# A change to a kernel

A Trainium2 kernel in Tile. Each change is traced through the code before it is run; then its result is given, and at the end why.

## The inputs

From the reference program:

~~~python
D_MODEL = 1024
BATCH = 1
SEQ = 1024
DEPTH = 1
HEAD_DIM = 64
BLOCK = 128
RMS_EPS = 1e-6
SUBLN_EPS = 1e-5
A_HEADS = 4
A_QK = A_HEADS * 2 * HEAD_DIM
A_WIDTH = A_HEADS * 2 * HEAD_DIM
B_HEADS = 8
B_KV_HEADS = 2
B_GROUP = B_HEADS // B_KV_HEADS
B_WIDTH = B_HEADS * HEAD_DIM
B_KV = B_KV_HEADS * HEAD_DIM
WINDOW = 128
C_HEADS = 8
C_WIDTH = C_HEADS * HEAD_DIM
N_BRANCH = 3
SPLITS = (A_QK, A_QK, A_WIDTH, A_WIDTH,
          B_WIDTH, B_KV, B_KV, B_WIDTH,
          C_WIDTH, C_WIDTH, C_WIDTH, C_HEADS, C_WIDTH,
          N_BRANCH * D_MODEL)
D_IN = sum(SPLITS)
kernel_name = "hybrid_diff_swa_fox_gated_block"
_drawn_inputs = setup_inputs
def setup_inputs(seed: int = 0) -> dict:
    key = jax.random.key(seed)
    ks = jax.random.split(key, 16)
    f32 = jnp.float32
    nrm = lambda k, shape: jax.random.normal(k, shape, dtype=f32)
    return {
        "x": nrm(ks[0], (BATCH, SEQ, D_MODEL)),
        "norm_gain": 1.0 + 0.05 * nrm(ks[1], (DEPTH, D_MODEL)),
        "w_in": nrm(ks[2], (DEPTH, D_MODEL, D_IN)) * D_MODEL ** -0.5,
        "b_forget": 0.1 * nrm(ks[3], (DEPTH, C_HEADS)),
        "lambda_q1": 0.1 * nrm(ks[4], (DEPTH, HEAD_DIM)),
        "lambda_k1": 0.1 * nrm(ks[5], (DEPTH, HEAD_DIM)),
        "lambda_q2": 0.1 * nrm(ks[6], (DEPTH, HEAD_DIM)),
        "lambda_k2": 0.1 * nrm(ks[7], (DEPTH, HEAD_DIM)),
        "subln_gain": 1.0 + 0.05 * nrm(ks[8], (DEPTH, 2 * HEAD_DIM)),
        "sinks": 0.5 * nrm(ks[9], (DEPTH, B_HEADS)),
        "w_up_a": nrm(ks[10], (DEPTH, A_WIDTH, D_MODEL)) * A_WIDTH ** -0.5,
        "w_up_b": nrm(ks[11], (DEPTH, B_WIDTH, D_MODEL)) * B_WIDTH ** -0.5,
        "w_up_c": nrm(ks[12], (DEPTH, C_WIDTH, D_MODEL)) * C_WIDTH ** -0.5,
        "w_o": nrm(ks[13], (DEPTH, D_MODEL, D_MODEL)) * D_MODEL ** -0.5,
        "final_gain": 1.0 + 0.05 * nrm(ks[14], (D_MODEL,)),
    }
def setup_inputs(seed=0):
    import zlib
    import numpy as np
    out = dict(_drawn_inputs(seed))
    spreads = {}
    factors = {'b_forget': 5.764,
     'lambda_k1': 7.219,
     'lambda_q2': 7.594,
     'lambda_k2': 2.919,
     'subln_gain': 4.479,
     'sinks': 8.0}
    for name, (base, spread) in spreads.items():
        noise = np.random.default_rng([zlib.crc32(name.encode()), seed]).standard_normal(out[name].shape)
        drawn = base * np.exp(spread * noise) if base else spread * noise
        out[name] = __import__('jax').numpy.asarray(drawn.astype(out[name].dtype))
    for name, factor in factors.items():
        out[name] = (out[name] * factor).astype(out[name].dtype)
    return out
~~~

## The kernel

This version passes the check below. Parts that the changes do not touch are left out, as marked.

~~~python
import math
from contextlib import ExitStack
import concourse.bass as bass
import concourse.tile as tile
from concourse import mybir
from concourse.masks import make_identity
from concourse._compat import with_exitstack
F32 = mybir.dt.float32
F32R = mybir.dt.float32r
AF = mybir.ActivationFunctionType
ALU = mybir.AluOpType
PSUM = bass.MemoryType.PSUM
DRAM = bass.MemoryType.DRAM
P = 128
S = 1024
D = 1024
NK = D // P
NB = S // P
NEG = -1.0e30
RMS_EPS = 1e-6
QA, KA, VA, GA = 0, 512, 1024, 1536
QB, KB, VB, GB = 2048, 2560, 2688, 2816
QC, KC, VC, FC, GC = 3328, 3840, 4352, 4864, 4872
GM = 5384
SCALE = 0.125
SLOPES_A = [2.0 ** (-2 * (h + 1)) for h in range(4)]
SLOPES_B = [2.0 ** (-(h + 1)) for h in range(8)]
LAM_INIT = 0.8 - 0.6 * math.exp(0.0)
NST, NW, NSF = 5, 4, 4
NE, NF, NQK = 6, 3, 16
BP, BS, BT, BY = 2, 2, 2, 2
LAG, AHEAD, TVLAG = 2, 3, 1
NROW = 6
DIRECT = [(0, d) for d in range(8)] + [(2, d) for d in (6, 7, 4, 5, 2, 3, 0, 1)]
NLAST, GPART, NY, NSUM = 6, 2, 5, 8.0
GATE_AT = {"b": (0, 1, 2, 3, 4, 4, 5, 5), "c": (1, 1, 2, 2, 3, 4, 5, 5)}
FILL_END, FILL_Z = 8, 1.5
FILL_0, FILL_B, FILL_C, FILL_A = 28, 0.8, 0.6, 0.75
NPW, UPAHEAD, WARM = 3, 2, 14
UPS = [(br, d) for br in "bca" for d in range(NK)]
WO_AT = {5 + 2 * n: (m, t) for n, (m, t) in enumerate((m, t) for m in ((0, 0), 3, 2, (1, 0)) for t in range(2))}
WO_I = {(0, 0): 0, (1, 0): 1, (1, 1): 2, 1: 3, 2: 4, 3: 5, 4: 6}
@with_exitstack
def hybrid_block_kernel(ctx, tc, x, norm_gain, w_in, b_forget, lambda_q1, lambda_k1, lambda_q2, lambda_k2,
# ... lines 45 to 47 left out
    out = out[0]
    norm_gain = norm_gain[0]
    w_in = w_in[0].rearrange("(kt p) e -> p kt e", p=P)
    w_o = w_o[0]
    w_up = {"a": w_up_a[0], "b": w_up_b[0], "c": w_up_c[0]}
    const = ctx.enter_context(tc.tile_pool(name="const", bufs=1))
    hp_ = ctx.enter_context(tc.tile_pool(name="hp", bufs=1))
    wp = ctx.enter_context(tc.tile_pool(name="wp", bufs=NW))
    small = ctx.enter_context(tc.tile_pool(name="small", bufs=4))
    dram = ctx.enter_context(tc.tile_pool(name="dram", bufs=1, space=DRAM))
    vd = dram.tile([S, 9, 2 * P], F32, name="vd")
    qd = dram.tile([2, 21 * P, S], F32, name="qd")
    cd = dram.tile([8, S], F32, name="cd")
    yd = {b: dram.tile([512, S], F32, name=f"yd_{b}") for b in "abc"}
    gmd = dram.tile([3, NK, P, S], F32, name="gmd")
    sgd = dram.tile([3, 4, P, S], F32, name="sgd")
    ssd = dram.tile([4, S], F32, name="ssd")
    rd = dram.tile([32, P], F32, name="rd")
    wod = dram.tile([7, 2, P, 4, 512], F32, name="wod")
    ident = const.tile([P, P], F32, name="ident")
    make_identity(nc, ident)
    A = 0.5 ** (1 / 3)
    eps_t = const.tile([P, 1], F32, name="eps_t")
    nc.vector.memset(eps_t, RMS_EPS / (A * A))
    def rstd_of(ss):
        s = small.tile([P, 1], F32, name="rx_s")
        nc.scalar.activation(s, ss, AF.Sqrt, bias=eps_t, scale=1.0 / (D * A * A))
        v = small.tile([P, 1], F32, name="rx_v")
        nc.vector.tensor_scalar(out=v, in0=ss, scalar1=-1.0 / D, scalar2=-RMS_EPS, op0=ALU.mult, op1=ALU.add)
        r = small.tile([P, 1], F32, name="rx_r")
        nc.vector.reciprocal(r, s)
        t = small.tile([P, 1], F32, name="rx_t")
        nc.vector.tensor_scalar(out=t, in0=r, scalar1=r, scalar2=v, op0=ALU.mult, op1=ALU.mult)
        nc.vector.scalar_tensor_tensor(t, t, 3.0 * A * A, r, ALU.add, ALU.mult)
        return t
    def split(src, hi, lo, act=False, eng=nc.gpsimd):
        if act:
            nc.scalar.copy(hi, src)
        else:
            nc.gpsimd.tensor_scalar(out=hi, in0=src, scalar1=1.0, scalar2=1.0, op0=ALU.mult, op1=ALU.mult)
        return eng.tensor_tensor(lo, src, hi.bitcast(F32), ALU.subtract)
    def mm3(ps, w, r, start=True, stop=True, n=4):
        for k in range(n):
            nc.tensor.matmul(ps, w[0][:, k, :], r[0][:, k, :], start=start and k == 0, stop=False)
            nc.tensor.matmul(ps, w[0][:, k, :], r[1][:, k, :], start=False, stop=False)
            nc.tensor.matmul(ps, w[1][:, k, :], r[0][:, k, :], start=False, stop=stop and k == n - 1)
    hb = {}
    for i in range(2):
        for j in range(2):
            hb[i, j] = [hp_.tile([P, 4, 512], F32R, name=f"h{i}{j}{t}", tag="h", bufs=8) for t in "hl"]
    sink_bc = const.tile([P, 8], F32, name="sink_bc")
    nsink = const.tile([P, 8], F32, name="nsink")
    bf_bc = const.tile([P, 8], F32, name="bf_bc")
    nlam = const.tile([P, 1], F32, name="nlam")
    qscale_b = const.tile([P, 4], F32, name="qscale_b")
    for h in range(8):
        nc.vector.memset(qscale_b[64 * (h % 2):64 * (h % 2) + 64, h // 2:h // 2 + 1], SCALE / SLOPES_B[h])
    lf = const.tile([P, NB, 8], F32, name="lf")
    ugains = const.tile([P, 1], F32, name="ugains")
    dens = const.tile([P, 32], F32, name="dens")
    ones = const.tile([P, 2], F32R, name="ones")
    nc.vector.memset(ones.bitcast(F32), 1.0)
    nc.scalar.activation(nlam, ones[:, 0:1].bitcast(F32), AF.Sqrt)
    behind = [None]
    def load_st(src):
        st = wp.tile([P, 4, P], F32, name="w_st", bufs=NST)
        behind[0] = nc.sync.dma_start(st, src)
        return st
    def load_half(col0, i):
        return load_st(w_in[:, 4 * i:4 * i + 4, col0:col0 + P])
    def operand(st, act=False):
        wh = wp.tile([P, 4, P], F32R, name="w_hi", bufs=NW)
        wl = wp.tile([P, 4, P], F32R, name="w_lo", bufs=NW)
        split(st, wh, wl, act)
        return wh, wl
    def direct_tile(col0, psum, act=False):
        w = [operand(load_half(col0, i), act) for i in range(2)]
        for c in range(2):
            ps = psum()
            mm3(ps, w[0], hb[0, c], stop=False)
            mm3(ps, w[1], hb[1, c], start=False)
            yield c, ps
    def strassen(a1, a2, b, psum, s_tile, u_tile, plus=None, act=True, early=False):
        (a11, a12), (a21, a22) = a1, a2
        def comb(x, y, op):
            t = s_tile()
            nc.vector.tensor_tensor(t, x, y, op)
            return t
# ... lines 136 to 173 left out
        mm3(q, operand(a22, act), b[4])
        if plus is not None:
            nc.vector.tensor_tensor(u3, u3, plus, ALU.add)
        nc.vector.tensor_tensor(u3, u3, q, ALU.subtract)
        yield 1, 0, u3
    v_cols = ([(VB, 128), (VC, 256)], [(VA, 128), (VC + 256, 256)], [(VA + 128, 128), (VA + 256, 256)])
    with tc.tile_pool(name="blk", bufs=8) as blk, \
            tc.tile_pool(name="ps_t", bufs=3, space=PSUM) as ps_t, \
            tc.tile_pool(name="ps_m", bufs=5, space=PSUM) as ps_m:
        def psum1():
            return ps_m.tile([P, 512], F32, name="pm")
        with tc.tile_pool(name="xp", bufs=2) as xp:
            last = {}
            def load_x(sb):
                xt = xp.tile([P, D], F32, name="xt", bufs=3)
                nc.sync.dma_start(xt, x[sb * P:(sb + 1) * P, :])
                return xt
            def prep(sb, xt):
                hr = xp.tile([P, D], F32, name="hr", bufs=3)
                ss = small.tile([P, 1], F32, name="ss")
                nc.scalar.activation(hr, xt, AF.Square, accum_out=ss)
                rstd = rstd_of(ss)
                j, o = divmod(sb, 4)
                for i in range(2):
                    cols = slice(i * 512, i * 512 + 512)
                    nc.vector.scalar_tensor_tensor(hr[:, cols], xt[:, cols], rstd, gain[:, cols], ALU.mult, ALU.mult)
                    pt = ps_t.tile([P, 4, P], F32, name="pt")
                    for k in range(4):
                        nc.tensor.transpose(pt[:, k, :], hr[:, (4 * i + k) * P:(4 * i + k + 1) * P], ident)
                    hs = hb[i, j][0][:, :, o * P:(o + 1) * P]
                    ls = hb[i, j][1][:, :, o * P:(o + 1) * P]
                    nc.scalar.copy(hs, pt)
                    last["dve"] = nc.vector.tensor_tensor(ls, pt, hs.bitcast(F32), ALU.subtract)
            def t_part(o, ms):
                sl = slice(o * P, o * P + P)
                def tmp():
                    return xp.tile([P, 4, P], F32, name="ts", tag="ts", bufs=6)
                def whole(pair, eng):
                    r = tmp()
                    eng.tensor_tensor(r, pair[0][:, :, sl].bitcast(F32), pair[1][:, :, sl].bitcast(F32), ALU.add)
                    return r
                def diff(a, b, eng):
                    r = tmp()
                    eng.tensor_tensor(r, a, b, ALU.subtract)
                    return r
                def put(m, r, eng):
                    hi, lo = (t[:, :, sl] for t in tb[m])
                    nc.scalar.copy(hi, r)
                    eng.tensor_tensor(lo, r, hi.bitcast(F32), ALU.subtract)
                v, g = nc.vector, nc.gpsimd
                if 2 in ms:
                    r12 = whole(hb[0, 1], v)
                    r22 = whole(hb[1, 1], v)
                    put(3, diff(r22, r12, v), g)
                    t1 = diff(r12, whole(hb[0, 0], g), v)
                    put(2, diff(r22, t1, v), g)
                else:
                    r2 = whole(tb[2], v)
                    put(1, diff(whole(hb[1, 1], g), r2, v), g)
                    put(4, diff(r2, whole(hb[1, 0], g), v), v)
            def load_vw(ch, dma=nc.sync):
                n = 392 if ch == 0 else 384
                w = []
                if ch == 0:
                    fc = xp.tile([P, 8, 8], F32, name="fc", bufs=1)
                for i in range(2):
                    wh = blk.tile([P, 4, n], F32R, name=f"vw_h{ch}{i}", tag="blk", padded_shape=[P, 4, 512])
                    wl = blk.tile([P, 4, n], F32R, name=f"vw_l{ch}{i}", tag="blk", padded_shape=[P, 4, 512])
                    (c0, n0), (c1, n1) = v_cols[ch]
                    for k0, nk, o, c, cn in ((0, 4, 0, c0, n0), (0, 2, n0, c1, n1), (2, 2, n0, c1, n1)):
                        ws = wp.tile([P, nk, cn], F32, name=f"vw_s{ch}", tag="w_st", bufs=NST)
                        dma.dma_start(ws, w_in[:, 4 * i + k0:4 * i + k0 + nk, c:c + cn])
                        last["lo"] = split(ws, wh[:, k0:k0 + nk, o:o + cn], wl[:, k0:k0 + nk, o:o + cn], True)
                    w.append((wh, wl))
                if ch == 0:
                    nc.sync.dma_start(fc, w_in[:, :, FC:FC + 8])
                    for i in range(2):
                        split(fc[:, 4 * i:4 * i + 4, :], w[i][0][:, :, 384:392], w[i][1][:, :, 384:392], True)
                return w, n
            def v_block(ch, w, n, sb):
                j, o = divmod(sb, 4)
                pv = psum1()
                for i in range(2):
                    for k in range(4):
                        a_hi, a_lo = (hb[i, j][t][:, k, o * P:(o + 1) * P] for t in range(2))
                        f, l = i == 0 and k == 0, i == 1 and k == 3
                        nc.tensor.matmul(pv[:, :n], a_hi, w[i][0][:, k, :], start=f, stop=False)
                        nc.tensor.matmul(pv[:, :n], a_hi, w[i][1][:, k, :], start=False, stop=False)
                        nc.tensor.matmul(pv[:, :n], a_lo, w[i][0][:, k, :], start=False, stop=l)
                vt = xp.tile([P, 3, 2 * P], F32R, name="vt")
                for a, u0, nu, wd in (((0, 0, 3, 64),), ((128, 0, 2, 64), (0, 2, 1, 128)), ((0, 0, 3, 128),))[ch]:
                    src = pv[:, a:a + P * nu].rearrange("p (g e) -> p g e", e=wd)
                    dst = vt[:, u0:u0 + nu, :].rearrange("p u (g t e) -> p (u g) t e", t=2, e=wd)
                    nc.scalar.copy(dst[:, :, 0, :], src)
                    nc.vector.tensor_tensor(dst[:, :, 1, :], src, dst[:, :, 0, :].bitcast(F32), ALU.subtract)
                if ch == 0:
                    nc.vector.tensor_tensor(lf[:, sb, :], pv[:, 384:392], bf_bc, ALU.add)
                nc.sync.dma_start(vd[sb * P:(sb + 1) * P, 3 * ch:3 * ch + 3, :], vt.bitcast(F32))
            def late_consts():
                nc.sync.dma_start(sink_bc, sinks[0].partition_broadcast(P))
                nc.vector.tensor_scalar_mul(nsink, sink_bc, -1.0)
                nc.sync.dma_start(bf_bc, b_forget[0].partition_broadcast(P))
                nc.sync.dma_start(ugains, subln_gain[0].unsqueeze(1))
                nc.vector.tensor_scalar_mul(ugains, ugains, 1.0 - LAM_INIT)
            def forget():
                lf2 = lf.rearrange("p a b -> p (a b)")
                az = xp.tile([P, 64], F32, name="az", bufs=1)
                nc.vector.scalar_tensor_tensor(az, lf2, -1.0, lf2, ALU.mult, ALU.min)
                ez = xp.tile([P, 64], F32, name="ez", bufs=1)
                nc.scalar.activation(ez, az, AF.Exp)
                u = xp.tile([P, 64], F32, name="u1", bufs=1)
                nc.vector.tensor_scalar_add(u, ez, 1.0)
                lu = xp.tile([P, 64], F32, name="lu", bufs=1)
                nc.scalar.activation(lu, u, AF.Ln)
                nc.vector.tensor_scalar_add(u, u, -1.0)
                zr = xp.tile([P, 64], F32, name="zr", bufs=1)
# ... lines 290 to 296 left out
                lfT, cT = (xp.tile([P, S], F32, name=f"fg{t}", tag="hr", bufs=3)[:8, :] for t in range(2))
                for half in range(2):
                    pt = ps_t.tile([P, 4, P], F32, name="ptc", tag="pt")
                    for j in range(4):
                        nc.tensor.transpose(pt[:8, j, :], lf[:, half * 4 + j, :], ident)
                    nc.vector.tensor_copy(lfT[:, half * 512:half * 512 + 512], pt[:8].rearrange("p a b -> p (a b)"))
                nc.vector.tensor_tensor_scan(out=cT, data0=lfT, data1=lfT, initial=0.0, op0=ALU.add, op1=ALU.min)
                nc.sync.dma_start(cd, cT)
            def lambdas():
                lam = xp.tile([P, 6, 64], F32, name="lam", tag="hr", bufs=3, padded_shape=[P, 16, 64])
                lam_t, lam_e = lam[:, 4, :2], lam[:, 5, :2]
                for j, v in enumerate((lambda_q1, lambda_k1, lambda_q2, lambda_k2)):
                    nc.sync.dma_start(lam[:, j, :], v[0].partition_broadcast(P))
                for j in range(2):
                    nc.vector.tensor_tensor_reduce(out=lam[:, 2 * j, :], in0=lam[:, 2 * j, :], in1=lam[:, 2 * j + 1, :],
                                                   op0=ALU.mult, op1=ALU.add, scale=1.0, scalar=0.0,
                                                   accum_out=lam_t[:, j:j + 1])
                nc.scalar.activation(lam_e, lam_t, AF.Exp)
                nc.vector.tensor_tensor(nlam, lam_e[:, 1:2], lam_e[:, 0:1], ALU.subtract)
                nc.vector.tensor_scalar_add(nlam, nlam, -LAM_INIT)
            warm = xp.tile([P, 512], F32R, name="warm", tag="vt", bufs=2, padded_shape=[P, 768])
            nc.gpsimd.memset(warm.bitcast(F32), 1.0)
            pw = psum1()
            for n in range(WARM):
                nc.tensor.matmul(pw, warm[:, :P], warm, start=True, stop=True)
            order = [0, 4, 1, 5, 2, 6, 3, 7]
            gain = xp.tile([P, D], F32, name="gain", bufs=1)
            nc.scalar.dma_start(gain, norm_gain.partition_broadcast(P))
            xts = {sb: load_x(sb) for sb in order[:2]}
            w0 = load_vw(0)
            for sb in order[2:]:
                xts[sb] = load_x(sb)
            late_consts()
            prep(0, xts[0])
            prep(4, xts[4])
            for n, sb in enumerate(order):
                v_block(0, *w0, sb)
                if n + 2 < NB:
                    prep(order[n + 2], xts[order[n + 2]])
            w0 = load_vw(1)
            for sb in range(NB):
                v_block(1, *w0, sb)
                if sb == 1:
                    lambdas()
                if sb == 3:
                    forget()
            w0 = load_vw(2)
            tb = {}
            for m in (2, 3):
                tb[m] = [blk.tile([P, 4, 512], F32R, name=f"t{m}{t}", tag="blk") for t in range(2)]
            for sb in range(NB):
                v_block(2, *w0, sb)
                if sb % 2:
                    with tc.issue_after(last["dve"].ins), tc.issue_after(last["lo"].ins):
                        t_part(sb // 2, (2, 3))
            for m in (1, 4):
                tb[m] = [blk.tile([P, 4, 512], F32R, name=f"t{m}{t}", tag="blk") for t in range(2)]
            for o in range(4):
                t_part(o, (1, 4))
        with tc.tile_pool(name="qkp", bufs=2, reuse_waits="tile") as qkp:
            def spill(row, scale, c, src):
                hi = qkp.tile([P, 512], F32R, name="qk_hi", bufs=3)
                lo = qkp.tile([P, 512], F32R, name="qk_lo", bufs=3)
                if isinstance(scale, float):
                    nc.scalar.activation(hi, src, AF.Copy, scale=scale)
                else:
                    nc.scalar.activation(hi, src, AF.Identity, scale=scale)
                nc.vector.scalar_tensor_tensor(lo, src, scale, hi.bitcast(F32), ALU.mult, ALU.subtract)
                for t, v in enumerate((hi, lo)):
                    nc.sync.dma_start(qd[t, row * P:row * P + P, c * 512:c * 512 + 512], v.bitcast(F32))
            for c, ps in direct_tile(KB, psum1, True):
                spill(20, 1.0, c, ps)
            def silu(row):
                def put(c, src):
                    sg = qkp.tile([P, 512], F32, name="sg", tag="qk_hi", bufs=3)
                    nc.scalar.activation(sg, src, AF.Sigmoid)
                    nc.vector.tensor_tensor(sg, src, sg, ALU.mult)
                    nc.sync.dma_start(sgd[row // 4, row % 4, :, c * 512:c * 512 + 512], sg)
                return put
            def sigm(bi, d):
                def put(c, src):
                    sg = qkp.tile([P, 512], F32, name="sg", tag="qk_hi", bufs=3)
                    nc.scalar.activation(sg, src, AF.Sigmoid)
                    nc.sync.dma_start(gmd[bi, d, :, c * 512:c * 512 + 512], sg)
                return put
            def qk(row, scale):
                return lambda c, src: spill(row, scale, c, src)
            tb.update(hb)
            def put(dst, k, src):
                hi, lo = (qkp.tile([P, 512], F32R, name=f"pw{t}", tag="pw", bufs=NPW) for t in "hl")
                split(src, hi, lo, True)
                for t, v in enumerate((hi, lo)):
                    nc.sync.dma_start(dst[t, :, k, :], v.bitcast(F32))
            def prepare():
                for k in range(4):
                    bs = []
                    for i in range(2):
                        for c in range(2):
                            t = qkp.tile([P, 512], F32, name="ws", bufs=4)
                            r0 = (4 * i + k) * P
                            with tc.issue_after(behind[0].ins):
                                nc.sync.dma_start(t, w_o[r0:r0 + P, c * 512:c * 512 + 512])
                            bs.append(t)
# ... lines 400 to 425 left out
            tiles += [(QB + t * P, qk(16 + t, qscale_b[:, t:t + 1])) for t in range(4)]
            for bi, col in enumerate((GA, GB, GC)):
                tiles += [(col + t * P, silu(4 * bi + t)) for t in range(4)]
            tiles += [(GM + (bi * NK + d) * P, sigm(bi, d)) for bi in (0, 2, 1) for d in range(NK)
                      if (bi, d) not in DIRECT]
            for n in range(0, len(tiles), 2):
# ... lines 432 to 434 left out
                for j, c, src in strassen(*[[load_half(tiles[n + j][0], i) for i in range(2)] for j in range(2)], tb, psum1,
                                          lambda: qkp.tile([P, 4, P], F32, name="w_sf", bufs=NSF),
                                          lambda: qkp.tile([P, 512], F32, name="u", bufs=6)):
                    tiles[n + j][1](c, src)
                    if n >= 2 and j == c:
                        next(prep_, None)
                first.close()
            for _ in prep_:
                pass
    cur = {}
    def fillers():
        for tiles, halves in ([([t], (1, 0)) for t in DIRECT[:-NLAST]] + [(DIRECT[-NLAST:], (1,)), (DIRECT[-NLAST:], (0,))]):
            for bi, d in tiles:
                w = [operand(load_half(GM + bi * D + d * P, i)) for i in range(2)]
                for c in halves:
                    ps = cur["psum"]()
                    for i in range(2):
                        for k in range(4):
                            f, l = i == 0 and k == 0, i == 1 and k == 3
                            r = hb[i, c]
                            nc.tensor.matmul(ps, w[i][0][:, k, :], r[0][:, k, :], start=f, stop=False)
                            nc.tensor.matmul(ps, w[i][0][:, k, :], r[1][:, k, :], start=False, stop=False)
                            nc.tensor.matmul(ps, w[i][1][:, k, :], r[0][:, k, :], start=False, stop=l)
                            if l:
                                pool, tg, nb = cur["row"]
                                gr = pool.tile([P, 512], F32, name="gr", tag=tg, bufs=nb)
# ... lines 461 to 467 left out
    def gate_tiles(br):
        yg[br] = [[hp_.tile([P, 4, 512], F32R, name=f"yg_{br}{c}{t}", tag="h", bufs=8) for t in range(2)]
                  for c in range(2)]
    def gate_load(br, t, c):
        sl = slice(c * 512, c * 512 + 512)
        srcs = [yd[br][t * P:t * P + P, sl], sgd["abc".index(br), t, :, sl]]
        if br == "a":
            srcs.append(rd[t * NB + 4 * c:t * NB + 4 * c + 4, :].rearrange("a b -> (a b)").partition_broadcast(P))
        ts = []
        for n, src in enumerate(srcs):
            pool, tg, nb = cur["row"] if n == 0 else (wp, "w_st", NST)
            ts.append(pool.tile([P, 512], F32, name="gate", tag=tg, bufs=nb))
            nc.sync.dma_start(ts[n], src)
        return ts
    def gate(br, t, c, ts):
        yt = ts[0]
        if br == "a":
            nc.vector.scalar_tensor_tensor(yt, yt, ugains, ts[2], ALU.mult, ALU.mult)
        nc.vector.tensor_tensor(yt, yt, ts[1], ALU.mult)
        split(yt, yg[br][c][0][:, t, :], yg[br][c][1][:, t, :], True, nc.vector)
    def gate_steps(br):
        ts = {}
        def load(n):
            ts[n] = gate_load(br, n % 4, n // 4)
        return [(lambda n=n: load(n), lambda n=n: gate(br, n % 4, n // 4, ts[n])) for n in range(8)]
    with tc.tile_pool(name="at", bufs=2, reuse_waits="tile") as at, \
            tc.tile_pool(name="ps_p", bufs=BP, space=PSUM, reuse_waits="tile") as ps_p, \
            tc.tile_pool(name="ps_s", bufs=BS, space=PSUM, reuse_waits="tile") as ps_s, \
            tc.tile_pool(name="ps_t2", bufs=BT, space=PSUM, reuse_waits="tile") as ps_t2, \
            tc.tile_pool(name="ps_y", bufs=BY, space=PSUM, reuse_waits="tile") as ps_y, \
            tc.manual_schedule(engines={mybir.EngineType.PE}):
        def psum2():
            return ps_p.tile([P, 512], F32, name="pj")
        cur["psum"] = psum2
        cur["row"] = at, "y_st", NY
        owed = [0.0]
        left = [16 * len(DIRECT)]
        cur["keep"] = FILL_END
        def fill(n):
            owed[0] += n
            while owed[0] >= 1:
                owed[0] -= 1
                if left[0] > cur["keep"]:
                    left[0] -= 1
                    next(filler)
        def load_rows(row, m, parts):
            r = slice(row * P + 64 * m, row * P + 64 * m + 64)
            ts = [None, None]
            for c in (1, 0):
                ts[c] = at.tile([P, 512], F32R, name="qk", tag="qk", bufs=NQK)
                for d, t in enumerate(parts):
                    nc.sync.dma_start(ts[c][64 * d:64 * d + 64, :].bitcast(F32), qd[t, r, c * 512:c * 512 + 512])
            return ts
        def load_q(row, m):
            return load_rows(row, m, (0, 1))
        def load_k(row, m):
            return [load_rows(row, m, (t, t)) for t in range(2)]
        def load_v(unit):
            v = at.tile([P, NB, 2 * P], F32R, name="v")
            nc.sync.dma_start(v.bitcast(F32), vd[:, unit, :].rearrange("(kb p) e -> p kb e", p=P))
            return v
        def scores(xq, kk, i, k0, n):
            ps = ps_s.tile([P, 512], F32, name="sc")
            q = xq[i // 4][:, (i % 4) * P:(i % 4) * P + P]
            c, o = divmod(k0, 512)
            n = max(n, 256)
            for t in range(2):
                nc.tensor.matmul(ps[:, :n], q, kk[t][c][:, o:o + n], start=t == 0, stop=t == 1)
            return ps
        def s_cost(n):
            return 2 * max(n, 256) / 2400
        def softmax_rows(xq, kk, i, cuts, bias, scale, tag, done):
            L = P * (i + 1)
            st_ = {"m": None}
            def chunk(k0, n, last):
                ps = scores(xq(), kk(), i, k0, n)
                if k0 == 0:
                    st_["e"] = at.tile([P, S], F32, name="e_" + tag, tag="f" if tag == "a2" else "e",
                                       bufs=NF if tag == "a2" else NE)
                e = st_["e"]
                m2 = small.tile([P, 1], F32, name="m")
                m = st_["m"]
                nc.vector.tensor_tensor_reduce(out=e[:, k0:k0 + n], in0=ps[:, :n], in1=bias(k0, n), op0=ALU.add,
                                               op1=ALU.min, scale=-scale, scalar=1.0e30 if m is None else m,
                                               accum_out=m2)
                st_["m"] = m2
                if last:
                    den = small.tile([P, 1], F32, name="den")
                    nc.scalar.activation(e[:, :L], e[:, :L], AF.Exp, bias=m2, scale=-1.0, accum_out=den)
                    r = small.tile([P, 1], F32, name="r")
                    nc.vector.reciprocal(r, den)
                    done(e, r, den)
            ends = cuts[1:] + [L]
            return [(s_cost(z - a), lambda a=a, z=z: chunk(a, z - a, z == L)) for a, z in zip(cuts, ends)]
        def normalise(e, r):
            nc.gpsimd.tensor_scalar(out=e, in0=e, scalar1=r, scalar2=1.0, op0=ALU.mult, op1=ALU.mult)
        ptz = [at.tile([P, 2, 512], F32R, name=f"ptz{j}", bufs=1) for j in range(2)]
# ... lines 565 to 567 left out
        def transposed(srcs, a=0):
            tp = ps_t2.tile([P, 512], F32, name="tp")
            for o, blk_ in srcs:
                nc.tensor.transpose(tp[:, o:o + P], blk_, ident)
            if a:
                nz[0] += 1
                pt = ptz[nz[0] % 2]
            else:
                pt = at.tile([P, 2, 512], F32R, name="pt", bufs=2)
            nc.scalar.copy(pt[:, 0, a:], tp[:, a:])
            nc.vector.tensor_tensor(pt[:, 1, a:], tp[:, a:], pt[:, 0, a:].bitcast(F32), ALU.subtract)
            return pt
        def pv_pair(g, w, lhs, nmm, done):
            st_ = {}
            ta, va = [], []
            for t in range(g + 1):
                last = t == g
                order = [2 * t + 1, 2 * t] if last else [2 * t, 2 * t + 1]
                def tr(t=t, last=last, order=order):
                    srcs = []
                    for j, kb in enumerate(order):
                        if kb <= 2 * g:
                            srcs.append((256 * j, w[2 * g][:, kb * P:kb * P + P]))
                        srcs.append((256 * j + P, w[2 * g + 1][:, kb * P:kb * P + P]))
                    st_[t] = transposed(srcs, P if last else 0)
                def pv(t=t, last=last, order=order):
                    if t == 0:
                        st_["y"] = ps_y.tile([P, 512], F32, name="y")
                    y = st_["y"]
                    mms = [(lt, st_[t][:, part, 256 * j:256 * j + 256]) for j, kb in enumerate(order)
                           for lt, part in lhs(kb)]
                    for n, (l_, r_) in enumerate(mms):
                        nc.tensor.matmul(y[:, :256], l_, r_, start=t == 0 and n == 0, stop=last and n == len(mms) - 1)
                    if last:
                        done(y)
                ta.append((0.44, tr))
                va.append((0.107 * 2 * nmm, pv))
            return ta, va
        def store_y64(y, n, dst):
            t = at.tile([64, 512], F32, name="y_lo", tag="y_st", bufs=NY)
            nc.scalar.copy(t[:, :n], y[64:128, :n])
            nc.vector.tensor_tensor(t[:, :n], y[0:64, :n], t[:, :n], ALU.add)
            nc.sync.dma_start(dst, t[:, :n] if len(dst.shape) == 2 else t[:, :n].rearrange("p (a b) -> p a b", b=P))
        posA = at.tile([P, S], F32, name="posA", bufs=1)
        nc.gpsimd.iota(posA, [[1, S]], base=-896, channel_multiplier=-1, allow_small_or_imprecise_dtypes=True)
        nc.gpsimd.affine_select(out=posA, in_=posA, pattern=[[-1, S]], compare_op=ALU.is_ge, fill=NEG, base=896,
                                channel_multiplier=1)
        posB = at.tile([P, 2 * P], F32, name="posB", bufs=1)
# ... lines 616 to 620 left out
        def part_b(u, kv, i):
            W = P if i == 0 else 2 * P
            nblk = W // P
            st_ = {}
            def score(hh):
                h = 4 * kv + hh
                if hh == 0:
                    st_["m"] = small.tile([P, 4], F32, name="m4")
                    st_["d"] = small.tile([P, 4], F32, name="d4")
                    st_["e"] = [at.tile([P, 2, 2 * P], F32, name="eb", tag="e", bufs=NE, padded_shape=[P, 2, 512])
                                for _ in range(2)]
                    st_["es"] = []
                m4, d4 = st_["m"], st_["d"]
                k0 = max(i - 1, 0) * P
                ps = ps_s.tile([P, 512], F32, name="sc")
                q = u["q"][hh][i // 4][:, (i % 4) * P:(i % 4) * P + P]
                for t in range(2):
                    nc.tensor.matmul(ps[:, :2 * P], q, u["k"][t][:, k0:k0 + 2 * P], start=t == 0, stop=t == 1)
                e = st_["e"][hh // 2][:, hh % 2, :W]
                nc.vector.tensor_tensor_reduce(out=e, in0=ps[:, :W], in1=posB[:, 2 * P - W:], op0=ALU.add,
# ... lines 641 to 644 left out
                if hh == 3:
                    s4 = small.tile([P, 4], F32, name="s4")
# ... lines 647 to 649 left out
                    r4 = small.tile([P, 4], F32, name="r4")
# ... lines 651 to 653 left out
            def tr(b):
                st_[b] = transposed([(hh * P, st_["es"][hh][:, b * P:b * P + P]) for hh in range(4)])
            def pv(b):
                if b == 0:
                    st_["y"] = ps_y.tile([P, 512], F32, name="y")
                lt = vb["v"][:, i - nblk + 1 + b, P * kv:P * kv + P]
                for part in range(2):
                    nc.tensor.matmul(st_["y"], lt, st_[b][:, part, :], start=b == 0 and part == 0,
                                     stop=b == nblk - 1 and part == 1)
                if b == nblk - 1:
                    store_y64(st_["y"], 512,
                              yd["b"].rearrange("(h e) s -> e h s", e=64)[:, 4 * kv:4 * kv + 4, i * P:(i + 1) * P])
            return ([(0.22, lambda hh=hh: score(hh)) for hh in range(4)], [(0.44, lambda b=b: tr(b)) for b in range(nblk)],
                    [(0.43, lambda b=b: pv(b)) for b in range(nblk)], lambda: None)
        def part_c(u, hp, hh, g):
            h = 2 * hp + hh
            q0 = 2 * g * P
            L = q0 + 2 * P
            st_ = {}
            w = {}
            def prep():
                if "ck" not in u:
                    u["ck"] = at.tile([P, S], F32, name="ck", tag="f", bufs=NF)
                    nc.sync.dma_start(u["ck"], cd[h].partition_broadcast(P))
                ck = u["ck"]
                dk = st_["dk"] = at.tile([P, S], F32, name="dk", tag="f", bufs=NF)
                nc.gpsimd.tensor_scalar(out=dk[:, :L], in0=ck[:, :L], scalar1=-1.0, scalar2=ck[:, q0:q0 + 1],
                                        op0=ALU.mult, op1=ALU.add)
                nc.gpsimd.affine_select(out=dk[:, L - P:L], in_=dk[:, L - P:L], pattern=[[-1, P]],
                                        compare_op=ALU.is_ge, fill=NEG, base=0, channel_multiplier=1)
            def done(i, e, r):
                n = P * (i + 1)
                normalise(e[:, :n], r)
                w[i] = e
                if i == 2 * g + 1:
                    dk = st_["dk"]
                    nc.gpsimd.affine_select(out=dk[:, q0:q0 + P], in_=dk[:, q0:q0 + P], pattern=[[-1, P]],
                                            compare_op=ALU.is_ge, fill=NEG, base=0, channel_multiplier=1)
            sa = []
            for i in (2 * g + 1, 2 * g):
                sa += softmax_rows(lambda: u["q"], lambda: u["k"], i, [0] if i < 4 else [0, 512],
                                   lambda k0, n: st_["dk"][:, k0:k0 + n], 1.0, "c", lambda e, r, d, i=i: done(i, e, r))
            def lhs(kb):
                lt = u["v"][:, kb, P * hh:P * hh + P]
                return [(lt, 0), (lt, 1)]
            ta, va = pv_pair(g, w, lhs, 2, lambda y: store_y64(y, 256, yd["c"][h * 64:h * 64 + 64,
                                                                               g * 256:g * 256 + 256]))
            return sa, ta, va, prep
        def part_a(u, h, g):
            w = {}
            es = {}
            def done(m, i, e, r, den):
                es[m, i] = e, r, den
                if m:
                    L = P * (i + 1)
                    (e1, r1, d1), (e2, r2, _) = es[0, i], es[1, i]
                    nc.vector.scalar_tensor_tensor(r2, r2, nlam, d1, ALU.mult, ALU.mult)
                    nc.vector.tensor_copy(dens[:, h * NB + i:h * NB + i + 1], d1)
                    nc.scalar.activation(e2[:, :L], e2[:, :L], AF.Identity, scale=r2)
                    nc.gpsimd.tensor_tensor(e1[:, :L], e1[:, :L], e2[:, :L], ALU.add)
                    w[i] = e1
            sa = []
            for i in (2 * g, 2 * g + 1):
                L = P * (i + 1)
                for m in range(2):
                    sa += softmax_rows(lambda m=m: u["q"][m], lambda m=m: u["k"][m], i, [0] if i < 4 else [0, 512],
                                       lambda k0, n, L=L: posA[:, S - L + k0:S - L + k0 + n], SLOPES_A[h],
                                       "a%d" % (m + 1), lambda e, r, d, m=m, i=i: done(m, i, e, r, d))
            def lhs(kb):
                v = u["v"]
                return [(v[:, kb, 0:P], 0), (v[:, kb, 0:P], 1), (v[:, kb, P:2 * P], 0)]
            def store(y):
                ya = at.tile([P, 512], F32, name="ya", tag="y_st", bufs=NY)
# ... lines 727 to 729 left out
                y2 = at.tile([P, 2, 256], F32R, name="y2", tag="y_st", bufs=NY)
                nc.gpsimd.tensor_tensor(ya[:, 256:], ya[:, :256], ya[:, :256], ALU.mult)
                split(ya[:, 256:], y2[:, 0, :], y2[:, 1, :], True)
                def sums():
                    pn = cur["psum"]()
                    for t in range(2):
                        nc.tensor.matmul(pn[:2, :256], ones, y2[:, t, :], start=t == 0, stop=t == 1)
                    nc.scalar.copy(ya[:1, :256], pn[:1, :256])
                    nc.sync.dma_start(ssd[h:h + 1, cols], ya[:1, :256])
                after(NSUM, sums)
            ta, va = pv_pair(g, w, lhs, 3, store)
            return sa, ta, va, lambda: None
        vb = {}
        def load_b(u, kv):
            if kv == 0:
                vb["v"] = load_v(0)
            r = slice(20 * P + 64 * kv, 20 * P + 64 * kv + 64)
            u["k"] = []
            for t in range(2):
                tg = ("e", NE) if kv and t else ("f", NF)
                k = at.tile([P, S], F32R, name=f"kb{kv}{t}", tag=tg[0], bufs=tg[1])
                for d in range(2):
                    nc.sync.dma_start(k[64 * d:64 * d + 64, :].bitcast(F32), qd[t, r, :])
                u["k"].append(k)
            u["q"] = [load_q(16 + 2 * kv + t, m) for t in range(2) for m in range(2)]
        vc = {}
        def load_c(u, hp, hh):
            if hh == 0:
                vc[hp] = load_v(1 + hp)
            u["v"] = vc[hp]
            u["q"] = load_q(hp, hh)
            u["k"] = load_k(4 + hp, hh)
        def load_a(u, h):
            u["v"] = load_v(5 + h)
            u["q"], u["k"] = [None, None], [None, None]
            for m in range(2):
                u["q"][m] = load_q(8 + h, m)
                u["k"][m] = load_k(12 + h, m)
        parts = []
        for kv in range(2):
            u = {}
            parts += [((lambda u=u, kv=kv: load_b(u, kv)) if i == 0 else None, "b", part_b(u, kv, i)) for i in range(NB)]
        for hp in range(4):
            for hh in range(2):
                u = {}
                parts += [((lambda u=u, hp=hp, hh=hh: load_c(u, hp, hh)) if g == 3 else None, "c", part_c(u, hp, hh, g))
                          for g in (3, 2, 1, 0)]
        for h in range(4):
            u = {}
            parts += [((lambda u=u, h=h: load_a(u, h)) if g == 3 else None, "a", part_a(u, h, g)) for g in (3, 2, 1, 0)]
        rate = {"b": FILL_B, "c": FILL_C, "a": FILL_A}
        pending_v = []
# ... lines 782 to 785 left out
        def after(t, f):
            later.append((clock[0] + t, f))
        def tick(c):
            clock[0] += c
            for e in list(later):
                if e[0] <= clock[0]:
                    later.remove(e)
                    e[1]()
        gq = [gb[0][0]] + [f for n in range(8) for f in ([gb[n + 1][0]] if n < 7 else []) + [gb[n][1]]]
        for n in range(len(parts) + LAG):
            if "free" in cur:
                if "b" not in yg:
# ... lines 798 to 800 left out
                del gq[:GPART]
            while ahead < min(n + AHEAD + 1, len(parts)):
                if parts[ahead][0]:
                    parts[ahead][0]()
                if ahead >= len(parts):
                    break
                ahead += 1
            if n == 0:
                fill(FILL_0)
                parts[0][2][3]()
            if n + 1 < len(parts):
                parts[n + 1][2][3]()
            sa = list(parts[n][2][0]) if n < len(parts) else []
            tv = []
            if n >= LAG:
                _, ta, va, _ = parts[n - LAG][2]
                for t, v in zip(ta, va):
                    tv.append(t)
                    pending_v.append(v)
                    if len(pending_v) > TVLAG:
                        tv.append(pending_v.pop(0))
            if n == len(parts) + LAG - 1:
                tv += pending_v
            kind = parts[min(n, len(parts) - 1)][1]
            cs, ct = sum(c for c, _ in sa), sum(c for c, _ in tv)
            ps_, pt_ = 0.0, 0.0
            while sa or tv:
                if sa and (not tv or (ps_ + 0.5 * sa[0][0]) * ct <= (pt_ + 0.5 * tv[0][0]) * cs):
                    c, f = sa.pop(0)
                    ps_ += c
# ... lines 831 to 842 left out
    with tc.tile_pool(name="st", bufs=2, reuse_waits="tile") as st, \
            tc.tile_pool(name="ps_3", bufs=8, space=PSUM, reuse_waits="tile") as ps_3:
        def psum3():
            return ps_3.tile([P, 512], F32, name="p3")
        def row_tile(src):
            t = st.tile([P, 512], F32, name="row", bufs=NROW)
            nc.sync.dma_start(t, src)
            return t
        def block(pool, n, tg, nb):
            return [pool.tile([P, 4, 512], F32R, name=f"{n}{t}", tag=tg, bufs=nb) for t in range(2)]
        cur["psum"] = psum3
        cur["row"] = st, "row", NROW
        mt = st.tile([P, NK, S], F32, name="mt", bufs=1)
        def norm_rstd():
            pn = psum3()
            nc.tensor.transpose(pn[:32, :P], dens, ident)
            d = st.tile([32, P], F32, name="n_d", bufs=1)
            nc.vector.tensor_copy(d, pn[:32, :P])
            v = st.tile([32, P], F32, name="n_v", bufs=1)
# ... lines 862 to 864 left out
            s = st.tile([32, P], F32, name="n_s", bufs=1)
# ... lines 866 to 873 left out
        def load_up(n):
            br, d = UPS[n]
            upt[n] = wp.tile([P, 4, P], F32, name="w_st", bufs=NST)
            upt[n, "dma"] = nc.sync.dma_start(upt[n], w_up[br].rearrange("(kt p) d -> p kt d", p=P)[:, :, d * P:d * P + P])
# ... lines 878 to 894 left out
        def load_wo(m, t, behind):
            if t == 0:
                pool, tg = (hp_, "h") if m in ((1, 1), 1, 4) else (st, "wo")
                wo[m] = block(pool, "wo", tg, 8)
            with tc.issue_after(behind.ins):
                nc.sync.dma_start(wo[m][t].bitcast(F32), wod[WO_I[m], t])
# ... lines 901 to 907 left out
        fg = [st.tile([P, 512], F32, name="fg", bufs=2) for _ in range(2)]
# ... lines 909 to 932 left out
        for sb in range(NB // 2):
            pair = (sb, sb + 4)
            halves = [[mt[:, 4 * i:4 * i + 4, s * P:s * P + P] for i in range(2)] for s in pair]
            xs = hp_.tile([P, 4, 512], F32, name="xs", tag="h", bufs=8)
            for j, s in enumerate(pair):
                nc.sync.dma_start(xs[:, 2 * j:2 * j + 2, :], x[s * P:s * P + P, :].rearrange("p (c e) -> p c e", c=2))
            ss2 = [small.tile([P, 2], F32, name="ss2") for _ in pair]
            seen = [0, 0]
            res = {}
            for j, c, u in strassen(*halves, wo, psum3,
                                    lambda: wp.tile([P, 4, P], F32, name="w_sf", tag="w_st", bufs=NST),
                                    lambda: st.tile([P, 512], F32, name="u", tag="row", bufs=NROW), xs[:, 2, :],
# ... lines 945 to 952 left out
                if seen[j] == 2:
                    ss = small.tile([P, 1], F32, name="ss")
# ... lines 955 to 960 left out
_INS = ['x', 'norm_gain', 'w_in', 'b_forget', 'lambda_q1', 'lambda_k1', 'lambda_q2', 'lambda_k2', 'subln_gain', 'sinks',
        'w_up_a', 'w_up_b', 'w_up_c', 'w_o', 'final_gain']
_OUTS = [((1, 1024, 1024), 'float32')]
def kernel(**inputs):
# ... lines 965 to 971 left out
    for name in _INS:
        a = _np.ascontiguousarray(inputs[name])
        arrays[f"in_{name}_dram"] = a
        args.append(nc.dram_tensor(f"in_{name}_dram", a.shape, _mybir.dt.from_np(a.dtype), kind="ExternalInput").ap())
    for i, (shape, dtype) in enumerate(_OUTS):
        dt = _mybir.dt.from_np(_np.dtype(dtype))
        args.append(nc.dram_tensor(f"out_{i}_dram", shape, dt, kind="ExternalOutput").ap())
# ... lines 979 to 984 left out
~~~

## The check

Each version is built for the chip and then run in the instruction-level simulator with its race detector on. The run must end, and the outputs must be finite and agree with the reference within bounds. A version can fail by a data race, a semaphore race, a deadlock, NaN or inf, wrong values, a read of memory that it has not written, or a refusal by the build. The simulator fills memory that was never written with NaN and refuses most reads of bytes that still belong to an earlier tile. Tile gives a tile its slot at its first write; tiles of one tag take their slots in the order in which the code first writes them, while other ready work may be reordered; a deadlock over slots is found when the kernel is built.

## Change 1, to the kernel above

~~~diff
--- before.py
+++ after.py
@@ -231,18 +231,20 @@
                     r2 = whole(tb[2], v)
                     put(1, diff(whole(hb[1, 1], g), r2, v), g)
                     put(4, diff(r2, whole(hb[1, 0], g), v), v)
-            def load_vw(ch, dma=nc.sync):
+            def load_vw(ch, mid=lambda: None):
                 n = 392 if ch == 0 else 384
                 w = []
                 if ch == 0:
                     fc = xp.tile([P, 8, 8], F32, name="fc", bufs=1)
                 for i in range(2):
+                    if i:
+                        mid()
                     wh = blk.tile([P, 4, n], F32R, name=f"vw_h{ch}{i}", tag="blk", padded_shape=[P, 4, 512])
                     wl = blk.tile([P, 4, n], F32R, name=f"vw_l{ch}{i}", tag="blk", padded_shape=[P, 4, 512])
                     (c0, n0), (c1, n1) = v_cols[ch]
                     for k0, nk, o, c, cn in ((0, 4, 0, c0, n0), (0, 2, n0, c1, n1), (2, 2, n0, c1, n1)):
                         ws = wp.tile([P, nk, cn], F32, name=f"vw_s{ch}", tag="w_st", bufs=NST)
-                        dma.dma_start(ws, w_in[:, 4 * i + k0:4 * i + k0 + nk, c:c + cn])
+                        nc.sync.dma_start(ws, w_in[:, 4 * i + k0:4 * i + k0 + nk, c:c + cn])
                         last["lo"] = split(ws, wh[:, k0:k0 + nk, o:o + cn], wl[:, k0:k0 + nk, o:o + cn], True)
                     w.append((wh, wl))
                 if ch == 0:
@@ -250,16 +252,15 @@
                     for i in range(2):
                         split(fc[:, 4 * i:4 * i + 4, :], w[i][0][:, :, 384:392], w[i][1][:, :, 384:392], True)
                 return w, n
-            def v_block(ch, w, n, sb):
+            def v_block(ch, w, n, sb, turns=((0, 0), (0, 1), (1, 0)), whole=False):
                 j, o = divmod(sb, 4)
                 pv = psum1()
-                for i in range(2):
-                    for k in range(4):
-                        a_hi, a_lo = (hb[i, j][t][:, k, o * P:(o + 1) * P] for t in range(2))
-                        f, l = i == 0 and k == 0, i == 1 and k == 3
-                        nc.tensor.matmul(pv[:, :n], a_hi, w[i][0][:, k, :], start=f, stop=False)
-                        nc.tensor.matmul(pv[:, :n], a_hi, w[i][1][:, k, :], start=False, stop=False)
-                        nc.tensor.matmul(pv[:, :n], a_lo, w[i][0][:, k, :], start=False, stop=l)
+                mms = [(i, k, t) for i in range(2) for k in range(4) for t in turns]
+                if whole:
+                    mms.sort(key=lambda e: turns.index(e[2]))
+                for m, (i, k, (a, b)) in enumerate(mms):
+                    nc.tensor.matmul(pv[:, :n], hb[i, j][a][:, k, o * P:(o + 1) * P], w[i][b][:, k, :], start=m == 0,
+                                     stop=m == len(mms) - 1)
                 vt = xp.tile([P, 3, 2 * P], F32R, name="vt")
                 for a, u0, nu, wd in (((0, 0, 3, 64),), ((128, 0, 2, 64), (0, 2, 1, 128)), ((0, 0, 3, 128),))[ch]:
                     src = pv[:, a:a + P * nu].rearrange("p (g e) -> p g e", e=wd)
@@ -320,19 +321,20 @@
             for n in range(WARM):
                 nc.tensor.matmul(pw, warm[:, :P], warm, start=True, stop=True)
             order = [0, 4, 1, 5, 2, 6, 3, 7]
+            xts = {0: load_x(0)}
             gain = xp.tile([P, D], F32, name="gain", bufs=1)
-            nc.scalar.dma_start(gain, norm_gain.partition_broadcast(P))
-            xts = {sb: load_x(sb) for sb in order[:2]}
-            w0 = load_vw(0)
+            nc.sync.dma_start(gain, norm_gain.partition_broadcast(P))
+            w0 = load_vw(0, lambda: xts.update({4: load_x(4)}))
             for sb in order[2:]:
                 xts[sb] = load_x(sb)
+            with tc.high_priority():
+                prep(0, xts[0])
             late_consts()
-            prep(0, xts[0])
-            prep(4, xts[4])
             for n, sb in enumerate(order):
-                v_block(0, *w0, sb)
-                if n + 2 < NB:
-                    prep(order[n + 2], xts[order[n + 2]])
+                v_block(0, *w0, sb, ((0, 0), (1, 0), (0, 1)), n < 3)
+                for m in range(1, 3) if n == 0 else (n + 2,):
+                    if m < NB:
+                        prep(order[m], xts[order[m]])
             w0 = load_vw(1)
             for sb in range(NB):
                 v_block(1, *w0, sb)
~~~

### Trace

1. The hunks in order.
   - `load_vw`: the `dma` parameter is replaced by `mid`, called at `i == 1`; staging DMAs (tag `w_st`, 5 slots) are fixed to `nc.sync`.
   - `v_block`: the nested matmul loops become a list `mms` driven by `turns` and `whole`; it touches one `pm` bank, `hb` and `w`.
   - Startup: `load_x(0)` now precedes `gain`, `gain` loads on sync, and `load_x(4)` runs inside `load_vw(0)`. `prep(0)` goes under `tc.high_priority()` ahead of `late_consts()`.
   - Main loop: `prep(4)` moves behind `v_block(0, *w0, 0)`, and the first three blocks use a grouped matmul order.

2. Call signatures. The calls are `load_vw(0, lambda: ...)`, `load_vw(1)` and `load_vw(2)`. None passes `dma=`, and the default `lambda: None` returns harmlessly at `i == 1`. `v_block(0, *w0, sb, ((0, 0), (1, 0), (0, 1)), n < 3)` expands to ch=0, w, n=392, sb, turns, whole. The later `v_block(1, *w0, sb)` and `v_block(2, *w0, sb)` take defaults. The parameter `whole` shares a name with the helper in `t_part`, but that helper is local to `t_part`. Both names resolve in their own function.

3. Does the rewritten loop still form the same product? With default turns, `mms` runs i=0,k=0: (0,0), (0,1), (1,0), then k=1, and so on. Index `a` picks the hi/lo part of `hb`, and `b` picks the part of `w[i]`. The old code did hi·hi, hi·lo, lo·hi, the same three in the same order. The count is 2·4·3 = 24. `start` is true at m=0 and `stop` at m=23, as before.

4. Grouped order, n=0, sb=0. The stable sort gives m=0..7 as (0,0) over i=0,k=0..3 then i=1,k=0..3. Next, m=8..15 are (1,0), and m=16..23 are (0,1). At n=3 (sb=5) `whole` is False, giving per-k triples (0,0), (1,0), (0,1). At n=7 (sb=7) it is the same. All 24 terms appear once in every case, so only fp32 summation order changes.

5. PSUM bits. Could the reordered group overwrite or add to stale sums? The PSUM page of the Trainium skill says a first matmul with the start flag clears written bits over its whole bank and quadrants and overwrites, while later ones accumulate. All 24 write the same range `pv[:, :392]`, 1568 bytes of a 2048-byte bank, on 128 partitions. The first covers every column the others name. No other group opens in that bank, because `pm` tiles are separate banks. After the group, the loop variable `a` is rebound by `for a, u0, nu, wd`, which is after its last matmul use; `n` and `o` are not rebound by `for m, (i, k, (a, b))`.

6. Are `hb` bytes written before each block reads them? `prep(sb)` writes `hb[0, j]` and `hb[1, j]` hi and lo at columns `o*P`.
   - n=0: sb=0 was prepared before the loop. Then `range(1, 3)` prepares order[1]=4 and order[2]=1.
   - n=1: sb=4 reads `hb[i, 1]` o=0, just prepared; then m=3 prepares 5.
   - n=2: sb=1 was prepared at n=0; m=4 prepares 2.
   - n=3: sb=5 was prepared at n=1.
   - n=5: m=7 prepares 7. n=6 and n=7 give m=8 and 9, refused by `m < NB`.
   - n=7: sb=7 was prepared at n=5.
   Each of the eight is prepared exactly once, always ahead in the code. The conditional expression parses as `range(1, 3) if n == 0 else (n + 2,)`.

7. `xt` slots. The tag has 3 buffers. First writes in code are x0, x4 (inside `mid`), then 1, 5, 2, 6, 3, 7. `prep` consumes 0, 4, 1, 5, 2, 6, 3, 7. The fourth load, x5, needs x0's slot, freed by `prep(0)`. Can `prep(0)` depend on something behind that load? It needs x0, `gain`, `eps_t` and `ident`, all traced earlier, plus fresh `hr`, `pt`, `ss` slots. It does not need x5, or anything queued behind it. x2 needs x4 to be released, and `prep(4)` needs only `hr` and `pt` slots, which earlier preps free. The chain moves forward, with no cycle.

8. `w_st` slots across `mid`. i=0 takes three staging tiles, then x4 loads, then i=1 takes three more. The sixth needs the first, whose readers are the split instructions for i=0, on ScalarE and GpSimd. These need only that DMA and `blk` tiles; 4 of 8 `blk` slots are used by chunk 0. `xts.update` runs while `xts` already exists as `{0: ...}`, so `xts[4]` exists when read.

9. `gain` on sync. It is a partition-broadcast of DRAM into [128, 1024] F32, with no cast or transpose. The DMA page of the Trainium skill permits plain copies from SP or ACT. Its tile is traced before `prep(0)`, so the read in `scalar_tensor_tensor` carries a dependency. Completion does not follow queue order, but the Tile-generated wait on this DMA covers the read.

10. `late_consts` after `prep(0)`. Which consumers could now come first? `bf_bc` is read in `v_block(0, ...)` at the `lf` add, still after `late_consts()`. `sink_bc`, `nsink` and `ugains` are used later. `prep(0)` reads none of them.

11. High priority. Does lifting `prep(0)` break slot order? It holds the first uses of `hr`, `ss`, `rx_*` and `pt`, so being early matches code order. Its transposes go to `pt` banks (3), separate from the warm-up `pm` bank; priority changes choice among ready work and drops no dependencies. The `hb` tiles have 8 slots for 8 tiles, with first writes 00, 10, then 01, 11 as before. The printed code does not use `tc.high_priority()` elsewhere, so its existence is a remaining build question.

12. Handles and removed adjacency. `last["dve"]` still ends at `prep(7)` and `last["lo"]` at `load_vw(2)` before `t_part` uses them; both are set before `issue_after`. The omitted middle lines of `forget` read `lf`, whose writers keep their order before it. Those lines are not judged.

13. Weighing. No fault follows from the printed lines. Pool sizes, tags and operand types are unchanged, so space does not grow. The riskiest access is the n=1 block reading `hb[i, 1]` after `prep(4)` moved; `for m in range(1, 3) if n == 0` closes it by tracing that write ahead of the read. The residual risk is `tc.high_priority()` and the schedule it yields. The forecast is a pass.

Verdict before the run: it passes the check (chance of passing: 91 in 100).

### Result

The version passed the check. It also gave the right result on a Trainium2 chip.

## Why change 1 passed

A near version read memory that it had not written, or went out of bounds:

~~~text
RuntimeError: Attempt to read data for sbuf tensor bf_bc_97 (id: 18) accessed memory that's uninitialized
~~~

From that version to this one:

~~~diff
--- before.py
+++ after.py
@@ -330,7 +330,6 @@
             with tc.high_priority():
                 prep(0, xts[0])
+            late_consts()
             for n, sb in enumerate(order):
-                if n == 1:
-                    late_consts()
                 v_block(0, *w0, sb, ((0, 0), (1, 0), (0, 1)), n < 3)
                 for m in range(1, 3) if n == 0 else (n + 2,):
~~~

The easiest place to break is the first read of `bf_bc`. The change moves `late_consts()` from before `prep(0, xts[0])` to after it, while `v_block` with `ch == 0` reads the constant in `nc.vector.tensor_tensor(lf[:, sb, :], pv[:, 384:392], bf_bc, ALU.add)`. Its only printed writer is `nc.sync.dma_start(bf_bc, b_forget[0].partition_broadcast(P))` inside `late_consts()`. Here that call stands directly before the loop, so the write is traced ahead of the read at `n == 0`, and Tile derives the wait from it.

The near version called it under `if n == 1:`, after `v_block` had been traced for `n == 0`. That first read had no earlier writer to depend on, and the simulator stopped with "sbuf tensor bf_bc_97 ... accessed memory that's uninitialized". The deciding rule is that a read waits only for writes traced before it. It comes from the Tile description and the code; the message confirms its effect.

`prep(0, xts[0])` reads nothing that `late_consts()` writes, so it may precede it. The `hb` columns stay safe because `range(1, 3) if n == 0` prepares blocks 4 and 1 before `n == 1` and `n == 2` use them.

The trace in hindsight. The forecast was right. Step 10 decided it: `bf_bc` is read "still after `late_consts()`", which is the exact access that failed in the near version.

Step 7 is false in "`prep(4)` needs only `hr` and `pt` slots": it also takes `ss`, `rx_s`, `rx_v`, `rx_r` and `rx_t` slots. Each is its tag's second use of 4, so no cycle arises there. The step also left untested the `bf_bc` DMA on sync behind x loads that wait for `prep(4)`, with the `lf` add ahead of `prep(4)` on VectorE.

Step 13 ranked the `hb` read riskiest; the run points to `bf_bc`.

The result settles the doubts on `tc.high_priority()` and the schedule. Step 12 left the omitted lines of `forget` unjudged.

To carry over. When a change moves a helper that loads constants across a loop or into one of its trips, find each constant's first reader and check that its write is traced before that reader's first trip, `n == 0` included.
